# A change to a kernel

A Trainium2 kernel in Tile. Each change is traced through the code before it is run; then its result is given, and at the end why.

## The inputs

From the reference program:

~~~python
D_MODEL = 2048
BATCH = 1
SEQ = 256
DEPTH = 1
CHUNK = 64
Q_BLOCK = 128
N_MIXERS = 3
RMS_EPS = 1e-6
SB_HEADS = 16
SB_HEAD_DIM = D_MODEL // SB_HEADS
HG_HEADS = 16
HG_KEY_DIM = D_MODEL // HG_HEADS
HG_VAL_DIM = D_MODEL // HG_HEADS
HG_WIDTH = HG_HEADS * HG_KEY_DIM
MLA_HEADS = 16
MLA_NOPE = 128
MLA_ROPE = 64
MLA_V = 128
MLA_Q_RANK = 768
MLA_KV_RANK = 512
ROPE_THETA = 10000.0
D_FF = 4 * D_MODEL
LEFT_CHUNKS = 8
BAND = LEFT_CHUNKS + 1
MIX_WIDTH = D_MODEL
ATTN_WIDTH = MIX_WIDTH // 2
POOL_WIDTH = MIX_WIDTH - ATTN_WIDTH
HEAD_DIM = 128
N_HEADS = ATTN_WIDTH // HEAD_DIM
REL_CLIP = 128
POOL_WINDOWS = (2, 4, 8, 16)
N_POOL_GROUPS = len(POOL_WINDOWS)
POOL_GROUP = POOL_WIDTH // N_POOL_GROUPS
IN_WIDTH = 3 * ATTN_WIDTH + POOL_WIDTH
D_FF_2 = 5632
CONV_WIDTH = 3
NORM_EPS = 1e-6
_drawn_inputs = setup_inputs
def setup_inputs(seed=0):
    out = dict(first_inputs(seed))
    for name, value in second_inputs(seed + 1).items():
        if name != "x":
            out[name + "_2"] = value
    return out
def setup_inputs(seed=0):
    import zlib
    import numpy as np
    out = dict(_drawn_inputs(seed))
    spreads = {}
    factors = {'norm_mix': 3.372,
     'norm_mlp': 2.848,
     'pre_mix_g_2': 3.315,
     'rel_bias_2': 4.647,
     'pool_scale_2': 3.78,
     'post_mix_g_2': 3.456,
     'pre_ffn_g_2': 3.311,
     'conv_b_2': 6.974,
     'post_ffn_g_2': 4.804}
    for name, (base, spread) in spreads.items():
        noise = np.random.default_rng([zlib.crc32(name.encode()), seed]).standard_normal(out[name].shape)
        drawn = base * np.exp(spread * noise) if base else spread * noise
        out[name] = __import__('jax').numpy.asarray(drawn.astype(out[name].dtype))
    for name, factor in factors.items():
        out[name] = (out[name] * factor).astype(out[name].dtype)
    return out
~~~

## The kernel

This version passes the check below.

~~~python
from contextlib import ExitStack
import concourse.bass as bass
import concourse.tile as tile
from concourse import mybir
from concourse._compat import with_exitstack
from concourse.masks import make_identity
F32 = mybir.dt.float32
F32R = mybir.dt.float32r
AF = mybir.ActivationFunctionType
ALU = mybir.AluOpType
AX = mybir.AxisListType
P = 128
T = 256
D = 2048
KD = D // P
NC = D // 512
HEADS1 = 16
HEADS2 = 8
NQ = 4
F2 = 5632
FC = 4
FT = F2 // P // FC
FTILES = 2 * FC * FT
EPS = 1e-6
RING = 50
GROUP = 8
BLK = 128
CHUNK = 64
HALVES = (slice(0, 256), slice(256, 512))
class Unit:
    def __init__(self, src, blocks, width, mm, evac):
        self.src = src
        self.blocks = blocks
        self.width = width
        self.mm = mm
        self.evac = evac
        self.acc = None
        self.halves = []
    def w(self, j):
        for a, b, hi, lo in self.halves:
            if a <= j < b:
                s = slice((j - a) * self.width, (j - a + 1) * self.width)
                return hi[:, s], lo[:, s]
        raise IndexError(j)
@with_exitstack
def tile_two_blocks(ctx: ExitStack, tc: tile.TileContext, xT, x_tok, w_q_k, w_v, w_o, w1, w2,
                    w_q_k2, w_u2, w_v2, w_pool, w_o2, w_up, w_down,
                    g_mix, vecs, g_fin, g_post, g_post2, rel, out):
    nc = tc.nc
    V, A, G, PE = nc.vector, nc.scalar, nc.gpsimd, nc.tensor
    const = ctx.enter_context(tc.tile_pool(name="const", bufs=1))
    wp = ctx.enter_context(tc.tile_pool(name="wp", bufs=3))
    ring = ctx.enter_context(tc.tile_pool(name="ring", bufs=RING))
    tmp = ctx.enter_context(tc.tile_pool(name="tmp", bufs=1))
    psa = ctx.enter_context(tc.tile_pool(name="psa", bufs=4, space=bass.MemoryType.PSUM))
    psx = ctx.enter_context(tc.tile_pool(name="psx", bufs=4, space=bass.MemoryType.PSUM))
    def slot(dt, name):
        return ring.tile([P, 512], dt, tag="slot", name=name)
    def t256(name):
        return tmp.tile([P, T], F32, tag="t256", name=name, bufs=10)
    def t384(name):
        return tmp.tile([P, 384], F32, tag="t384", name=name, bufs=6)
    def small(name):
        return tmp.tile([P, 8], F32, tag="small", name=name, bufs=10)
    def rbt(name):
        return tmp.tile([P, T], F32, tag="rb", name=name, bufs=2)
    def aux(name):
        return psx.tile([P, 512], F32, tag="aux", name=name)
    def accum(name):
        return psa.tile([P, 512], F32, tag="acc", name=name)
    units = []
    tasks = {}
    queue = {}
    late = {}
    hurried = set()
    clock = [0]
    st = {}
    def at(step, place, fn):
        tasks.setdefault((step, place), []).append(fn)
    def run(step, place):
        for fn in tasks.pop((step, place), []):
            fn()
    def later(n, fn):
        if st.get("now"):
            fn()
        else:
            queue.setdefault(clock[0] + n, []).append(fn)
    def hold(first, n, step=None, place="A"):
        for k in range(first, first + n):
            late[k] = (first + n if step is None else step, place)
    def hi_copy(dst, src, scale=1.0):
        A.activation(out=dst[:, 0:T], in_=src, func=AF.Copy, scale=scale)
    def lo_copy(dst, src):
        V.tensor_tensor(out=dst[:, T:2 * T], in0=src, in1=dst[:, 0:T].bitcast(F32), op=ALU.subtract)
    def lo_scaled(dst, src, g):
        V.scalar_tensor_tensor(out=dst[:, T:2 * T], in0=src, scalar=g,
                               in1=dst[:, 0:T].bitcast(F32), op0=ALU.mult, op1=ALU.subtract)
    def load(i):
        u = units[i]
        n = u.blocks * u.width
        u.raw = wp.tile([P, 2048], F32, tag="raw", name=f"raw{i}", bufs=3)
        nc.sync.dma_start(out=u.raw[:, 0:n], in_=u.src)
    def halves(i):
        u = units[i]
        b0 = (u.blocks + 1) // 2
        for a, b in ((0, b0), (b0, u.blocks)):
            hi = wp.tile([P, 1024], F32R, tag="hi", name=f"hi{i}_", bufs=6)
            lo = wp.tile([P, 1024], F32R, tag="lo", name=f"lo{i}_", bufs=6)
            u.halves.append((a, b, hi, lo))
            yield a * u.width, b * u.width, hi, lo
    def split(i, eng=V):
        raw = units[i].raw
        for a, b, hi, lo in halves(i):
            hi, lo = hi[:, 0:b - a], lo[:, 0:b - a]
            A.activation(out=hi, in_=raw[:, a:b], func=AF.Copy)
            yield lambda a=a, b=b, hi=hi, lo=lo: eng.tensor_tensor(
                out=lo, in0=raw[:, a:b], in1=hi.bitcast(F32), op=ALU.subtract)
    def block(u, j, op, first, last):
        hi, lo = u.w(j)
        if last:
            PE.matmul(u.acc[:, 0:T], lhsT=lo, rhs=op[:, 0:T], start=False, stop=False)
            PE.matmul(u.acc, lhsT=hi, rhs=op, start=False, stop=True)
        else:
            PE.matmul(u.acc, lhsT=hi, rhs=op, start=first, stop=False)
            PE.matmul(u.acc[:, 0:T], lhsT=lo, rhs=op[:, 0:T], start=False, stop=False)
    def features(u, ops, order=None, part=None):
        order = range(u.blocks) if order is None else order
        a, b = part or (0, len(order))
        n = len(order)
        if a == 0:
            u.acc = accum("acc")
        def lead(k):
            PE.matmul(u.acc, lhsT=u.w(order[k])[0], rhs=ops[order[k]], start=k == 0, stop=k == n - 1)
        def rest(k):
            PE.matmul(u.acc[:, 0:T], lhsT=u.w(order[k])[1], rhs=ops[order[k]][:, 0:T], start=False, stop=False)
        for g in range(a, b, GROUP):
            some = range(g, min(g + GROUP, b))
            for f in ((rest, lead) if b == n and some[-1] == n - 1 and g else (lead, rest)):
                for k in some:
                    f(k)
    def pair(i, ops, order, tail, mid=None, end=None):
        u, v = units[i], units[i + 1]
        n = len(order)
        features(u, ops, order, (0, n - tail))
        if mid:
            mid()
        features(v, ops, order, (0, n - tail))
        features(u, ops, order, (n - tail, n))
        features(v, ops, order, (n - tail, n))
        if end:
            end()
    def keep_warm(n):
        ps = aux("ps_warm")
        for _ in range(n):
            PE.matmul(ps[:, 0:P], lhsT=ones, rhs=ones, start=True, stop=True)
    def nothing(u):
        pass
    def tokens(some, accs, first, last, one_by_one):
        wide = [slice(0, 512)]
        todo = [(n, k, t, c) for n, (u, _) in enumerate(some) for k in range(u.blocks)
                for t in range(2) for c in (HALVES if len(accs) > 2 and t else wide)]
        if one_by_one:
            todo.sort(key=lambda x: (x[2], x[3].start))
        for n, k, t, c in todo:
            u, ops = some[n]
            hi, lo = u.w(k)
            xh = ops[k][:, t * P:(t + 1) * P]
            xl = ops[k][:, T + t * P:T + (t + 1) * P]
            acc = accs[2][:, c] if c.start else accs[t][:, c]
            PE.matmul(acc, lhsT=xh, rhs=hi[:, c], start=first and n == k == 0, stop=False)
            PE.matmul(acc, lhsT=xh, rhs=lo[:, c], start=False, stop=False)
            PE.matmul(acc, lhsT=xl, rhs=hi[:, c], start=False,
                      stop=last and n == len(some) - 1 and k == u.blocks - 1)
    def token_units(srcs, ops, evac, apart=0):
        accs = []
        at_k = 0
        i0, n = len(units), len(srcs)
        def mine(j, at_k):
            u = units[i0 + j]
            return u, [ops[at_k + k] for k in range(u.blocks)]
        for j, (src, nk) in enumerate(srcs):
            def mm(u, j=j, at_k=at_k):
                if j == 0:
                    accs.extend(accum("acc") for _ in range(3 if apart else 2))
                if j < n - apart:
                    tokens([mine(j, at_k)], accs, j == 0, j == n - 1, False)
                elif j == n - apart:
                    ks = [at_k + sum(x[1] for x in srcs[j:m]) for m in range(j, n)]
                    tokens([mine(j + m, k) for m, k in enumerate(ks)], accs, j == 0, True, True)
            def ev(u, j=j):
                if j == n - 1:
                    evac(accs)
            units.append(Unit(src, nk, 512, mm, ev))
            at_k += nk
    def whole(u):
        t = t256("half")
        A.activation(out=t, in_=u.acc[:, T:2 * T], func=AF.Copy)
        return t
    def squares(src, col):
        junk = slot(F32, "junk")[:, 0:src.shape[-1]]
        A.activation(out=junk, in_=src, func=AF.Square, accum_out=col)
    def root(src, dst):
        A.activation(out=dst, in_=src, func=AF.Ln, scale=1.0 / D, bias=eps)
        A.activation(out=dst, in_=dst, func=AF.Exp, scale=-0.5)
    def diag(col):
        dg = t256("diag")
        for t in range(2):
            V.tensor_scalar(out=dg[:, t * P:(t + 1) * P], in0=ident, scalar1=col[:, t:t + 1],
                            scalar2=None, op0=ALU.mult)
        return dg
    def spread(name):
        st[name] = rbt(name)
        ps = aux("ps_rb")
        PE.matmul(ps[:, 0:T], lhsT=ones, rhs=st[name + "_d"], start=True, stop=True)
        A.activation(out=st[name], in_=ps[:, 0:T], func=AF.Copy)
    def column_root(cols, dst):
        v = small("v")
        V.tensor_reduce(out=v[:, 0:1], in_=cols, axis=AX.X, op=ALU.add)
        root(v[:, 0:1], dst)
    def factor_of(c, rb, col):
        for t in range(2):
            column_root(c[:, 4 * t:4 * t + 4], c[:, 8 + t:9 + t])
        st[col] = c[:, 8:10]
        st[rb + "_d"] = diag(st[col])
    def columns(name):
        st[name] = const.tile([P, 16], F32, name=name)
        return st[name]
    resT = {}
    turned = {}
    def turn(n):
        for b in range(2):
            ps = aux("ps_turn")
            for t in range(2):
                for c in range(2):
                    f = 2 * b + c
                    PE.transpose(ps[:, c * T + t * P:c * T + (t + 1) * P],
                                 resT[n, t][:, f * P:(f + 1) * P], ident)
            turned[n, b] = ps
    def operands(ops, n, gain, order=(0, 1, 2, 3)):
        for f in order:
            m = 4 * n + f
            ops[m] = slot(F32R, "a")
            src, g = turned[n, f // 2][:, (f % 2) * T:(f % 2 + 1) * T], gains[gain][:, m:m + 1]
            hi_copy(ops[m], src, g)
            lo_scaled(ops[m], src, g)
    xin = []
    res = []
    def res_of(m):
        return res[m // 2][:, (m % 2) * T:(m % 2 + 1) * T]
    qk = {}
    zz = {}
    A1 = {}
    o1 = {}
    V1 = {}
    def evac_scaled(store, h, part, r):
        def f(u):
            if part == 0:
                store[h] = slot(F32, "qk")
            t = whole(u)
            def by_factor():
                V.tensor_tensor(out=store[h][:, part * T:(part + 1) * T], in0=t, in1=st[r], op=ALU.mult)
            def g():
                V.tensor_tensor(out=t, in0=u.acc[:, 0:T], in1=t, op=ALU.add)
                if r in st:
                    by_factor()
                else:
                    unscaled.append(by_factor)
            later(1, g)
        return f
    unscaled = []
    def scale_some(n):
        for fn in unscaled[0:n]:
            fn()
        del unscaled[0:n]
    def mm_start(u):
        for k, v in enumerate(units[0:4]):
            v.acc = accum("acc") if k < 2 else aux("acc")
        for n in range(4):
            for v in units[0:4]:
                some = range(4 * n, 4 * n + 4)
                for k in some:
                    PE.matmul(v.acc, lhsT=v.w(k)[0], rhs=xin[k], start=k == 0, stop=False)
                for k in some:
                    PE.matmul(v.acc[:, 0:T], lhsT=v.w(k)[1], rhs=xin[k][:, 0:T], start=False, stop=k == KD - 1)
    def mm_spread(rb, ops):
        def f(u):
            features(u, ops, None, (0, KD // 2))
            spread(rb)
            features(u, ops, None, (KD // 2, KD))
        return f
    SPREAD1 = 7
    for h in range(HEADS1):
        for part in range(2):
            i = len(units)
            mm = (mm_start if i == 0 else nothing if i < 4 else
                  mm_spread("rb1", xin) if i == SPREAD1 else (lambda u: features(u, xin)))
            units.append(Unit(w_q_k[h, part], KD, BLK, mm, evac_scaled(qk, h, part, "rb1")))
    for k in range(4):
        hold(k, 1, 4 + k // 3, "ABC"[k % 3])
    for t in range(2):
        at(2 + t, "B", lambda t=t: load_tokens(t))
        for n in range(NC):
            at(5 + t, ("ABCC", "BBCC")[t][n], lambda n=n, t=t: squares(resT[n, t], st["c1"][:, 4 * t + n:4 * t + n + 1]))
    at(4, "B", lambda: load_vectors())
    at(9, "C", lambda: prepare())
    at(SPREAD1, "A", lambda: factor_of(st["c1"], "rb1", "col1"))
    for k in range(4):
        at(SPREAD1 + 1 + k // 3, "ABC"[k % 3], lambda: scale_some(2))
    def sb_scores(h):
        ps = aux("ps_z")
        q, k = qk[h][:, 0:T], qk[h][:, T:2 * T]
        PE.matmul(ps[:, 0:T], lhsT=k[:, 0:P], rhs=q, start=True, stop=True)
        PE.matmul(ps[:, T:T + P], lhsT=k[:, P:T], rhs=q[:, P:T], start=True, stop=True)
        zz[h] = ps
    def later_only(ap, fill):
        d = ap[:, 0:384].rearrange("p (b q) -> p b q", b=3)[:, 0:3:2, :]
        G.affine_select(out=d, in_=d, pattern=[[0, 2], [1, P]], compare_op=ALU.is_gt,
                        fill=fill, base=0, channel_multiplier=-1)
    scale = float(P) ** -0.5
    def sb_chain(h):
        z, e = t384("z"), t384("e")
        V.tensor_scalar(out=z, in0=zz[h][:, 0:384], scalar1=scale, scalar2=None, op0=ALU.mult)
        V.scalar_tensor_tensor(out=e, in0=z, scalar=-1.0, in1=z, op0=ALU.mult, op1=ALU.min)
        zz[h] = (z, e)
        def a():
            A.activation(out=e, in_=e, func=AF.Exp)
            A.activation(out=e, in_=e, func=AF.Ln, bias=1.0)
            later(1, b)
        def b():
            V.scalar_tensor_tensor(out=e, in0=z, scalar=0.0, in1=e, op0=ALU.max, op1=ALU.add)
            later_only(e, 0.0)
            later(1, c)
        def c():
            hi, lo = slot(F32R, "sp_hi"), slot(F32R, "sp_lo")
            A.activation(out=hi[:, 0:384], in_=e, func=AF.Copy)
            zz[h] = (z, e, hi, lo)
            later(1, d)
        def d():
            _, _, hi, lo = zz[h]
            V.tensor_tensor(out=lo[:, 0:384], in0=e, in1=hi[:, 0:384].bitcast(F32), op=ALU.subtract)
        later(1, a)
    def sb_sums(h):
        z, sp, hi, lo = zz[h]
        ps = aux("ps_s")
        PE.matmul(ps[:, 0:384], lhsT=tri, rhs=hi[:, 0:384], start=True, stop=False)
        PE.matmul(ps[:, 0:384], lhsT=tri, rhs=lo[:, 0:384], start=False, stop=False)
        PE.matmul(ps[:, P:T], lhsT=ones, rhs=sp[:, T:384], start=False, stop=True)
        zz[h] = (z, ps)
    def sb_chain_c(h):
        z, ps = zz.pop(h)
        a = slot(F32, "A1")
        V.tensor_tensor(out=z, in0=z, in1=ps[:, 0:384], op=ALU.subtract)
        later_only(z, -1e30)
        A1[h] = a
        later(1, lambda: A.activation(out=a[:, 0:384], in_=z, func=AF.Exp))
    for h in range(HEADS1):
        s = max(2 * h, SPREAD1 - 1 + 3 * h // 2)
        at(s + 2, "E", lambda h=h: sb_scores(h))
        at(s + 3, "A", lambda h=h: sb_chain(h))
        at(s + 4, "E", lambda h=h: sb_sums(h))
        at(s + 5, "A", lambda h=h: sb_chain_c(h))
    def evac_values(vt, c, col):
        def f(accs):
            vt[c] = []
            for t in range(2):
                v = slot(F32, "V")
                A.activation(out=v, in_=accs[t], func=AF.Copy, scale=st[col][:, t:t + 1])
                vt[c].append(v)
        return f
    def attend(h, probs, vt, o):
        c, d = h // 4, (h % 4) * P
        ps = aux("ps_o")
        PE.matmul(ps[:, 0:T], lhsT=vt[c][0][:, d:d + P], rhs=probs[h][:, 0:T], start=True, stop=False)
        PE.matmul(ps[:, P:T], lhsT=vt[c][1][:, d:d + P], rhs=probs[h][:, T:384], start=False, stop=True)
        o[h] = ps
    def attend_out(h, o):
        t, ps = slot(F32R, "o"), o[h]
        hi_copy(t, ps[:, 0:T])
        later(1, lambda: lo_copy(t, ps[:, 0:T]))
        o[h] = t
    BV1 = len(units)
    for c in range(4):
        token_units([(w_v[c, j], 4) for j in range(4)], xin, evac_values(V1, c, "col1"))
    for c in range(3):
        for j in range(4):
            s = BV1 + 4 * c + 4 + j
            at(s, "E", lambda h=4 * c + j: attend(h, A1, V1, o1))
            at(s + 1, "A", lambda h=4 * c + j: attend_out(h, o1))
    a2 = {}
    a4 = {}
    def evac_residual(n, then=None):
        def f(accs):
            for t in range(2):
                V.tensor_tensor(out=resT[n, t], in0=accs[t], in1=resT[n, t], op=ALU.add)
            if then:
                later(1, lambda: then(n))
        return f
    def squares2(n):
        for t in range(2):
            squares(resT[n, t], st["c2"][:, 4 * t + n:4 * t + n + 1])
    BO1 = len(units)
    at(BO1, "A", lambda: columns("c2"))
    for j in range(4):
        at(BO1 + j // 2, "E", lambda h=12 + j: attend(h, A1, V1, o1))
        at(BO1 + j // 2 + 1, "A", lambda h=12 + j: attend_out(h, o1))
    for n in range(NC):
        token_units([(w_o[n, j], 4) for j in range(4)], o1, evac_residual(n, squares2))
        if n < NC - 1:
            at(len(units), "E", lambda n=n: turn(n))
            at(len(units) + 1, "A", lambda n=n: operands(a2, n, "mlp"))
    def last_turn(ops, gain, then):
        def f():
            turn(NC - 1)
            operands(ops, NC - 1, gain)
            then()
        return f
    hid = {}
    def evac_hidden(f):
        def g(u):
            t, w = whole(u), t256("sq_relu")
            def h():
                V.tensor_tensor(out=t, in0=u.acc[:, 0:T], in1=t, op=ALU.add)
                V.scalar_tensor_tensor(out=t, in0=t, scalar=0.0, in1=st["rb2"], op0=ALU.max, op1=ALU.mult)
                later(1, square)
            def square():
                A.activation(out=w, in_=t, func=AF.Square)
                hid[f] = slot(F32R, "hid")
                hi_copy(hid[f], w)
                later(1, lambda: lo_copy(hid[f], w))
            later(1, h)
        return g
    def pairs(first, ops, n, tail, mid=None, end=None):
        def f(m):
            if m == 0:
                return lambda u: pair(first, ops, list(range(n)), tail, mid, end)
            if m == 1:
                return nothing
            return lambda u: features(u, ops)
        hold(first, 2)
        hurried.add(first - 1)
        return f
    def last_sums(n):
        for t in range(2):
            r, w, i = resT[n, t], slot(F32, "w"), 4 * t + n
            st["normed", n, t] = w
            squares(r, st["c3"][:, i:i + 1])
            V.tensor_tensor(out=w, in0=r, in1=bc[n], op=ALU.mult)
            squares(w, st["c4"][:, i:i + 1])
    bc = []
    def broadcast(src):
        bc.clear()
        for n in range(NC):
            t = slot(F32, "gain")
            nc.gpsimd.dma_start(out=t, in_=src[:, n * 512:(n + 1) * 512])
            bc.append(t)
    for q in range(NQ):
        last = q == NQ - 1
        if q == 0:
            mm = pairs(len(units), a2, KD, 4, last_turn(a2, "mlp", lambda: factor_of(st["c2"], "rb2", "col2")),
                       lambda: spread("rb2"))
        else:
            mm = lambda f: (lambda u: features(u, a2))
        for f in range(KD):
            units.append(Unit(w1[q, f], KD, BLK, mm(f), evac_hidden(f)))
        if last:
            at(len(units), "A", lambda: (broadcast(g_fin), columns("c3"), columns("c4")))
        for n in range(NC):
            token_units([(w2[q, n, j], 4) for j in range(4)], hid, evac_residual(n, last_sums if last else None))
            if last and n < NC - 1:
                at(len(units), "E", lambda n=n: turn(n))
                at(len(units) + 1, "A", lambda n=n: operands(a4, n, "both"))
    B2 = len(units)
    def factor34():
        c, s, w = small("col34"), small("s4"), small("w4")
        for t in range(2):
            column_root(st["c3"][:, 4 * t:4 * t + 4], c[:, t:t + 1])
            V.tensor_reduce(out=s[:, t:t + 1], in_=st["c4"][:, 4 * t:4 * t + 4], axis=AX.X, op=ALU.add)
        st["col3"], st["col34"] = c, c[:, 4:6]
        V.tensor_tensor(out=c[:, 2:4], in0=c[:, 0:2], in1=c[:, 0:2], op=ALU.mult)
        V.tensor_tensor(out=w[:, 0:2], in0=s[:, 0:2], in1=c[:, 2:4], op=ALU.mult)
        root(w[:, 0:2], w[:, 2:4])
        V.tensor_tensor(out=c[:, 4:6], in0=c[:, 0:2], in1=w[:, 2:4], op=ALU.mult)
        st["rb34_d"] = diag(c[:, 4:6])
    def normed(n):
        for t in range(2):
            resT[n, t] = st.pop(("normed", n, t))
            A.activation(out=resT[n, t], in_=resT[n, t], func=AF.Copy, scale=st["col3"][:, t:t + 1])
    for n in range(NC):
        at(B2 + 4 + 2 * n, "B", lambda n=n: normed(n))
    qk2 = {}
    ss = {}
    P2 = {}
    o2 = {}
    V2 = {}
    mm = pairs(len(units), a4, KD, 4, last_turn(a4, "both", factor34), lambda: spread("rb34"))
    for h in range(HEADS2):
        for part in range(2):
            units.append(Unit(w_q_k2[h, part], KD, BLK, mm(2 * h + part), evac_scaled(qk2, h, part, "rb34")))
    def ca_scores(h):
        ps = aux("ps_s2")
        q, k = qk2[h][:, 0:T], qk2[h][:, T:2 * T]
        PE.matmul(ps[:, 0:P], lhsT=q[:, 0:P], rhs=k[:, 0:P], start=True, stop=True)
        PE.matmul(ps[:, P:384], lhsT=q[:, P:T], rhs=k, start=True, stop=True)
        b = tmp.tile([P, 384], F32, tag="bias", name="bias", bufs=2)
        nc.sync.dma_start(out=b, in_=rel[h])
        G.memset(b[0:CHUNK, CHUNK:P], -1e30)
        G.memset(b[0:CHUNK, P + 3 * CHUNK:384], -1e30)
        ss[h] = (ps, b)
    tiles = ((0, P), (P, 384))
    def ca_chain(h):
        ps, b = ss[h]
        s, c = t384("s"), small("mx")
        ss[h] = s
        V.scalar_tensor_tensor(out=s, in0=ps[:, 0:384], scalar=scale, in1=b, op0=ALU.mult, op1=ALU.add)
        for n, (x0, x1) in enumerate(tiles):
            V.tensor_reduce(out=c[:, n:n + 1], in_=s[:, x0:x1], axis=AX.X, op=ALU.max, negate=True)
        def e():
            for n, (x0, x1) in enumerate(tiles):
                A.activation(out=s[:, x0:x1], in_=s[:, x0:x1], func=AF.Exp, bias=c[:, n:n + 1],
                             accum_out=c[:, 2 + n:3 + n])
            later(1, f)
        def f():
            V.reciprocal(out=c[:, 4:6], in_=c[:, 2:4])
            for n, (x0, x1) in enumerate(tiles):
                V.tensor_scalar(out=s[:, x0:x1], in0=s[:, x0:x1], scalar1=c[:, 4 + n:5 + n],
                                scalar2=None, op0=ALU.mult)
        later(1, e)
    def ca_turn(h):
        s = ss[h]
        ps = aux("ps_pt")
        for n in range(3):
            PE.transpose(ps[:, n * P:(n + 1) * P], s[:, n * P:(n + 1) * P], ident)
        ss[h] = ps
    def ca_keep(h):
        p = slot(F32, "P2")
        A.activation(out=p[:, 0:384], in_=ss.pop(h)[:, 0:384], func=AF.Copy)
        P2[h] = p
    for h in range(HEADS2):
        s = B2 + max(2 * h, 1)
        at(s + 2, "E", lambda h=h: ca_scores(h))
        at(s + 3, "A", lambda h=h: ca_chain(h))
        at(s + 4, "E", lambda h=h: ca_turn(h))
        at(s + 5, "A", lambda h=h: ca_keep(h))
    BU = len(units)
    pooled = {}
    def counts():
        st["inv"] = []
        for n in range(2):
            iv = slot(F32, "inv")
            for k in range(2):
                w = 2 << (2 * n + k)
                V.memset(iv[:, k * T:(k + 1) * T], 1.0 / w)
                V.tensor_scalar(out=pos[:, 16:32], in0=pos[:, 0:16], scalar1=float(w), scalar2=None, op0=ALU.min)
                V.reciprocal(out=iv[:, k * T:k * T + 16], in_=pos[:, 16:32])
            st["inv"].append(iv)
    at(BU, "C", counts)
    def padded(name):
        return tmp.tile([P, 16 + T], F32, tag="pad", name=name, bufs=3)
    def evac_u(m):
        def f(u):
            g = m // 2
            t, x = whole(u), padded("u")
            G.memset(x[:, 0:16], 0.0)
            def sums():
                V.tensor_tensor(out=t, in0=u.acc[:, 0:T], in1=t, op=ALU.add)
                V.tensor_tensor(out=x[:, 16:16 + T], in0=t, in1=st["rb34"], op=ALU.mult)
                y = padded("y")
                G.tensor_tensor(out=y[:, 2:272], in0=x[:, 2:272], in1=x[:, 1:271], op=ALU.add)
                for k in range(1, g + 1):
                    w, sh = padded("w"), 1 << k
                    G.tensor_tensor(out=w[:, 2 * sh:272], in0=y[:, 2 * sh:272], in1=y[:, sh:272 - sh], op=ALU.add)
                    y = w
                mean = t256("mean")
                G.tensor_tensor(out=mean, in0=y[:, 16:272],
                                in1=st["inv"][g // 2][:, (g % 2) * T:(g % 2 + 1) * T], op=ALU.mult)
                G.tensor_tensor(out=mean, in0=mean, in1=x[:, 16:272], op=ALU.subtract)
                pooled[m] = slot(F32R, "pooled")
                def keep():
                    hi_copy(pooled[m], mean)
                    later(1, lambda: lo_copy(pooled[m], mean))
                later(3, keep)
            later(1, sums)
        return f
    for m in range(8):
        units.append(Unit(w_u2[m], KD, BLK, lambda u: features(u, a4), evac_u(m)))
    BV2 = len(units)
    token_units([(w_v2[0, j], 4) for j in range(4)], a4, evac_values(V2, 0, "col34"))
    def mm_pool(u):
        for g in range(4):
            ps = aux("ps_pool")
            for dt in range(2):
                half = ps[:, dt * T:(dt + 1) * T]
                for kt in range(2):
                    hi, lo = u.w(g * 4 + kt * 2 + dt)
                    op = pooled[2 * g + kt]
                    PE.matmul(half, lhsT=hi, rhs=op[:, 0:T], start=kt == 0, stop=False)
                    PE.matmul(half, lhsT=hi, rhs=op[:, T:2 * T], start=False, stop=False)
                    PE.matmul(half, lhsT=lo, rhs=op[:, 0:T], start=False, stop=kt == 1)
            for dt in range(2):
                m = 2 * g + dt
                half, by = ps[:, dt * T:(dt + 1) * T], gains["pool"][:, m:m + 1]
                o2[8 + m] = slot(F32R, "p")
                hi_copy(o2[8 + m], half, by)
                lo_scaled(o2[8 + m], half, by)
    units.append(Unit(w_pool, 16, BLK, mm_pool, nothing))
    token_units([(w_v2[1, j], 4) for j in range(4)], a4, evac_values(V2, 1, "col34"))
    BO2 = len(units)
    for h in range(8):
        s = BV2 + 4 + h if h < 4 else BO2
        at(s, "E", lambda h=h: attend(h, P2, V2, o2))
        at(s + 1, "A", lambda h=h: attend_out(h, o2))
    class Ordered:
        def __getitem__(self, k):
            return o2[(k + 8) % 16]
    mg = {}
    def evac_o2(n):
        def f(accs):
            if n == 0:
                st["c5"] = const.tile([P, 16], F32, name="c5")
            c = st["c5"]
            for t in range(2):
                mg[n, t] = slot(F32, "m")
                parts = [accs[1][:, HALVES[0]], accs[-1][:, HALVES[1]]]
                if n < NC - 1 or t == 0:
                    squares(accs[t], c[:, 4 * t + n:4 * t + n + 1])
                else:
                    for x, part in enumerate(parts):
                        squares(part, c[:, 7 + x:8 + x])
                if n == NC - 1:
                    column_root(c[:, 4 * t:4 + 5 * t], c[:, 9 + t:10 + t])
                if n == NC - 1 and t == 1:
                    join(2, 0)
                if n < NC - 1 or t == 0:
                    V.tensor_tensor(out=mg[n, t], in0=accs[t], in1=bc[n], op=ALU.mult)
                if n == NC - 1 and t == 0:
                    join(0, 0)
                    join(1, 0)
            st["last_m"] = parts
        return f
    def join(n, t):
        r = resT[n, t]
        V.scalar_tensor_tensor(out=r, in0=mg[n, t], scalar=st["c5"][:, 9 + t:10 + t], in1=r,
                               op0=ALU.mult, op1=ALU.add)
    at(BO2, "A", lambda: broadcast(g_post))
    for n in range(NC):
        token_units([(w_o2[n, j], 4) for j in range(4)], Ordered(), evac_o2(n), 1 if n == NC - 1 else 0)
    BF = len(units)
    a6 = {}
    def mm_first(u):
        three = units[BF:BF + 3]
        parts = split(BF + 2, G)
        c6 = columns("c6")
        def operands6(n):
            operands(a6, n, "ffn", (0, 2, 1, 3))
        def products(n, some):
            for k in (0, 2, 1, 3):
                for v in some:
                    block(v, 4 * n + k, a6[4 * n + k], n == k == 0, n == k == 3)
        for v in three:
            v.acc = accum("acc")
        two, third = three[0:2], three[2:3]
        keep_warm(9)
        join(0, 1)
        turn(0)
        join(1, 1)
        operands6(0)
        turn(1)
        next(parts)()
        products(0, two)
        join(2, 1)
        operands6(1)
        turn(2)
        next(parts)()
        products(1, two)
        for part, half in zip(st["last_m"], HALVES):
            V.tensor_tensor(out=mg[NC - 1, 1][:, half], in0=part, in1=bc[NC - 1][:, half], op=ALU.mult)
        join(3, 0)
        join(3, 1)
        products(0, third)
        operands6(2)
        turn(3)
        products(2, two)
        products(1, third)
        operands6(3)
        products(3, two[0:1])
        products(3, two[1:2])
        products(2, third)
        products(3, third)
        def squares6(n):
            for t in range(2):
                squares(resT[n, t], c6[:, 4 * t + n:4 * t + n + 1])
        for n in range(NC):
            at(BF + 1, "ABCC"[n], lambda n=n: squares6(n))
        at(BF + 2, "A", lambda: factor_of(c6, "rb6", "col6"))
    ff = {}
    gate = {}
    K_TANH = 0.7978845608028654
    def conv(u, n, then):
        t, c = whole(u), t256("c")
        def f():
            V.tensor_tensor(out=t, in0=u.acc[:, 0:T], in1=t, op=ALU.add)
            V.tensor_tensor(out=t, in0=t, in1=st["rb6"], op=ALU.mult)
            later(1, g)
        def g():
            A.activation(out=c, in_=t, func=AF.Identity, bias=cw[:, 4 * n + 3:4 * n + 4],
                         scale=cw[:, 4 * n + 2:4 * n + 3])
            later(1, h)
        def h():
            V.scalar_tensor_tensor(out=c[:, 1:T], in0=t[:, 0:T - 1], scalar=cw[:, 4 * n + 1:4 * n + 2],
                                   in1=c[:, 1:T], op0=ALU.mult, op1=ALU.add)
            V.scalar_tensor_tensor(out=c[:, 2:T], in0=t[:, 0:T - 2], scalar=cw[:, 4 * n:4 * n + 1],
                                   in1=c[:, 2:T], op0=ALU.mult, op1=ALU.add)
            later(1, lambda: then(c))
        later(1, f)
    def evac_gate(n, f):
        def then(c):
            s = t256("s")
            A.activation(out=s, in_=c, func=AF.Square)
            def a():
                V.tensor_scalar(out=s, in0=s, scalar1=0.044715 * K_TANH, scalar2=K_TANH, op0=ALU.mult, op1=ALU.add)
                G.tensor_tensor(out=s, in0=s, in1=c, op=ALU.mult)
                later(1, b)
            def b():
                A.activation(out=s, in_=s, func=AF.Tanh)
                later(1, d)
            def d():
                gate[f] = t256("gate")
                V.scalar_tensor_tensor(out=gate[f], in0=s, scalar=1.0, in1=c, op0=ALU.add, op1=ALU.mult)
            later(1, a)
        return lambda u: conv(u, n, then)
    def evac_up(n, f):
        def then(c):
            G.tensor_tensor(out=c, in0=gate.pop(f), in1=c, op=ALU.mult)
            def keep():
                ff[f] = slot(F32R, "ff")
                hi_copy(ff[f], c)
                later(1, lambda: lo_copy(ff[f], c))
            later(1, keep)
        return lambda u: conv(u, n, then)
    ya = {}
    def evac_down(fc, n):
        def f(accs):
            last = fc == FC - 1
            if last and n == 0:
                st["c7"] = const.tile([P, 16], F32, name="c7")
            if last and n == NC - 1:
                return end(accs)
            for t in range(2):
                if fc == 0:
                    ya[n, t] = slot(F32, "y")
                    A.activation(out=ya[n, t], in_=accs[t], func=AF.Copy)
                    continue
                y = ya[n, t]
                V.tensor_tensor(out=y, in0=accs[t], in1=y, op=ALU.add)
                if last:
                    c = st["c7"]
                    later(1, lambda y=y, t=t: squares(y, c[:, 4 * t + n:4 * t + n + 1]))
                    later(2, lambda y=y: V.tensor_tensor(out=y, in0=y, in1=bc[n], op=ALU.mult))
        return f
    def end(accs):
        c = st["c7"]
        n = NC - 1
        sq = [[c[:, 3:4]], [c[:, 7:8], c[:, 8:9]]]
        factor, known, dg = [c[:, 9:10], c[:, 10:11]], c[:, 11:14], t256("diag")[:, 0:P]
        def more(x, src, dst):
            V.tensor_scalar(out=dst, in0=src, scalar1=1.0 / D, scalar2=known[:, x:x + 1], op0=ALU.mult, op1=ALU.add)
        def raise_to(t, src, x):
            A.activation(out=factor[t], in_=src, func=AF.Ln, scale=1.0 / D, bias=known[:, x:x + 1])
            A.activation(out=factor[t], in_=factor[t], func=AF.Exp, scale=-0.5)
        def add(t, part, acc, col):
            y = ya[n, t][:, part]
            V.tensor_tensor(out=y, in0=acc[:, part], in1=y, op=ALU.add)
            squares(y, col)
        def result(m, t):
            y = ya[m, t]
            V.scalar_tensor_tensor(out=y, in0=y, scalar=factor[t], in1=resT[m, t], op0=ALU.mult, op1=ALU.add)
            store(nc.sync, y, m, t)
        def store(queue, y, m, t):
            queue.dma_start(out=out[t * P:(t + 1) * P, m * 512:(m + 1) * 512], in_=y)
        def gained(t):
            V.tensor_tensor(out=ya[n, t], in0=ya[n, t], in1=bc[n], op=ALU.mult)
        for t in range(2):
            V.tensor_reduce(out=known[:, t:t + 1], in_=c[:, 4 * t:4 * t + 3], axis=AX.X, op=ALU.add)
        V.tensor_scalar(out=known[:, 0:2], in0=known[:, 0:2], scalar1=1.0 / D, scalar2=EPS, op0=ALU.mult, op1=ALU.add)
        add(0, slice(0, 512), accs[0], sq[0][0])
        raise_to(0, sq[0][0], 0)
        gained(0)
        add(1, HALVES[0], accs[1], sq[1][0])
        for m in (1, 2, 3):
            result(m, 0)
        more(1, sq[1][0], known[:, 2:3])
        ps = aux("ps_end")
        PE.matmul(ps, lhsT=ident, rhs=resT[0, 1], start=True, stop=False)
        add(1, HALVES[1], accs[2], sq[1][1])
        result(0, 0)
        raise_to(1, sq[1][1], 2)
        gained(1)
        keep_warm(7)
        V.tensor_scalar(out=dg, in0=ident, scalar1=factor[1], scalar2=None, op0=ALU.mult)
        PE.matmul(ps, lhsT=dg, rhs=ya[0, 1], start=False, stop=True)
        y = slot(F32, "y_end")
        A.activation(out=y, in_=ps, func=AF.Copy)
        store(nc.scalar, y, 0, 1)
        for m in (1, 2, 3):
            result(m, 1)
    nth = 0
    for fc in range(FC):
        for f in range(FT):
            for part in range(2):
                n = part * FC * FT + fc * FT + f
                mm = (mm_first if nth == 0 else nothing if nth < 3 else
                      mm_spread("rb6", a6) if nth == 3 else (lambda u: features(u, a6)))
                units.append(Unit(w_up[n], KD, BLK, mm, (evac_up if part else evac_gate)(n, f)))
                nth += 1
        if fc == FC - 1:
            at(len(units), "A", lambda: broadcast(g_post2))
            at(len(units) + 6, "A", lambda: A.preload_act_table_set("natural_log_exp_and_others"))
        for n in range(NC):
            w = w_down[fc, n]
            token_units([(w[:, a * 512:min(a + 4, FT) * 512], min(4, FT - a)) for a in range(0, FT, 4)],
                        ff, evac_down(fc, n), 2 if fc == FC - 1 and n == NC - 1 else 0)
    for n in range(4):
        hold(BF + n, 1, BF + 3 + n % 2, "C")
    gains = {}
    with tc.manual_schedule():
        g1 = const.tile([P, KD], F32, name="g1")
        A.dma_start(out=g1, in_=g_mix)
        for n in range(KD // 2):
            res.append(slot(F32, "res"))
        early = [[slot(F32, "raw0") for n in range(4)] for i in range(2)]
        for i in range(2, 5):
            units[i].raw = wp.tile([P, 2048], F32, tag="raw", name=f"raw{i}", bufs=3)
        ones = const.tile([P, P], F32, name="ones")
        V.memset(ones, 1.0)
        keep_warm(9)
        A.preload_act_table_set("natural_log_exp_and_others")
        def first_raw(i, n):
            return early[i][n] if i < 2 else units[i].raw[:, n * 512:(n + 1) * 512]
        for n in range(4):
            for m in range(4):
                if m < 2:
                    x = 2 * n + m
                    nc.sync.dma_start(out=res[x], in_=xT[:, x * 512:(x + 1) * 512])
                nc.sync.dma_start(out=first_raw(m, n), in_=units[m].src[:, n * 512:(n + 1) * 512])
        nc.sync.dma_start(out=units[4].raw, in_=units[4].src)
        columns("c1")
        vec = const.tile([P, 4 * KD + 8 + 4 * FTILES], F32, name="vec")
        for n, nm in enumerate(("mlp", "fin", "pre", "ffn")):
            gains[nm] = vec[:, n * KD:(n + 1) * KD]
        gains["mix"], gains["pool"] = g1, vec[:, 4 * KD:4 * KD + 8]
        cw = vec[:, 4 * KD + 8:4 * KD + 8 + 4 * FTILES]
        ident = const.tile([P, P], F32, name="ident")
        tri = const.tile([P, P], F32R, name="tri")
        tri32 = slot(F32, "tri32")[:, 0:P]
        eps = const.tile([P, 1], F32, name="eps")
        pos = const.tile([P, 32], F32, name="pos")
        posi = const.tile([P, 16], mybir.dt.int32, name="posi")
        both = const.tile([P, KD], F32, name="both")
        make_identity(nc, ident)
        G.memset(eps, EPS)
        G.affine_select(out=tri32, in_=ones, pattern=[[-1, P]], compare_op=ALU.is_ge, fill=0.0,
                        base=0, channel_multiplier=1)
        V.tensor_copy(out=tri, in_=tri32)
        G.iota(posi, pattern=[[1, 16]], base=1, channel_multiplier=0)
        for i in range(3):
            list(halves(i))
        for n in range(4):
            units[3].halves.append((4 * n, 4 * n + 4, slot(F32R, "hi3"), slot(F32R, "lo3")))
        def first_split(i, n):
            part = slice(0, 512) if i == 3 else slice((n % 2) * 512, (n % 2 + 1) * 512)
            _, _, hi, lo = units[i].halves[n if i == 3 else n // 2]
            A.activation(out=hi[:, part], in_=first_raw(i, n), func=AF.Copy)
            V.tensor_tensor(out=lo[:, part], in0=first_raw(i, n), in1=hi[:, part].bitcast(F32), op=ALU.subtract)
        for n in range(4):
            for k in range(4 * n, 4 * n + 4):
                x = slot(F32R, "xin")
                hi_copy(x, res_of(k), g1[:, k:k + 1])
                lo_scaled(x, res_of(k), g1[:, k:k + 1])
                xin.append(x)
                for i in ((0,), (), (), (1, 2, 3))[k % 4]:
                    first_split(i, n)
        gains["both"] = both
        def load_tokens(t):
            for n in range(NC):
                resT[n, t] = slot(F32, "resT")
                nc.sync.dma_start(out=resT[n, t], in_=x_tok[t * P:(t + 1) * P, n * 512:(n + 1) * 512])
        def load_vectors():
            nc.sync.dma_start(out=vec, in_=vecs)
        def prepare():
            up = cw[:, 2 * FTILES:4 * FTILES]
            V.tensor_scalar(out=up, in0=up, scalar1=0.5, scalar2=None, op0=ALU.mult)
            V.tensor_copy(out=pos[:, 0:16], in_=posi)
            V.tensor_tensor(out=both, in0=gains["fin"], in1=gains["pre"], op=ALU.mult)
        n = len(units)
        rest = None
        for i, u in enumerate(units):
            parts = iter(()) if i < 2 or i + 2 >= n or i + 2 == BF + 2 else split(i + 2)
            for p, place in enumerate("ABC"):
                clock[0] = 100 + 3 * i + p
                if rest:
                    rest()
                for fn in queue.pop(clock[0], []):
                    fn()
                for k in range(max(0, i - 4), i):
                    if late.get(k, (k + 1, "A")) == (i, place):
                        st["now"] = k in hurried
                        units[k].evac(units[k])
                        st["now"] = False
                run(i, place)
                if p == 0 and 1 < i < n - 3:
                    load(i + 3)
                rest = next(parts, None)
            u.mm(u)
            run(i, "E")
        units[n - 1].evac(units[n - 1])
def _blocks(w, kt, nt):
    return w.reshape(kt, P, nt, P).transpose(2, 1, 0, 3)
def _rows(w, kt, nc):
    return w.reshape(4, kt // 4, P, nc, 512).transpose(3, 0, 2, 1, 4)
def _gain(g):
    return g.reshape(-1, P).T
def kernel(**inputs):
    import numpy as np
    import concourse.bacc as bacc
    from concourse.bass_utils import run_bass_kernel_spmd as launch
    a = {k: np.asarray(v) for k, v in inputs.items()}
    x = a["x"][0]
    wq = a["sb_w_qkv"][0]
    wi = a["w_in_2"][0]
    aw = D // 2
    w2 = a["mlp_w2"][0].reshape(NQ, D, D)
    wo2 = a["w_o_2"][0]
    rb = a["rel_bias_2"][0]
    conv = np.concatenate([a["conv_w_2"][0], a["conv_b_2"][0][None]], 0)
    conv = conv.reshape(4, FTILES, P).transpose(2, 1, 0).reshape(P, -1)
    q, k = np.arange(P)[:, None], np.arange(T)[None, :]
    far = np.clip(np.concatenate([q - k[:, 0:P], q + P - k], 1), -128, 128) + 128
    arrays = {
        "xT": x.T.reshape(KD, P, T).transpose(1, 0, 2),
        "x_tok": x,
        "w_q_k": np.stack([_blocks(wq[:, 0:D], KD, 16), _blocks(wq[:, D:2 * D], KD, 16)], 1),
        "w_v": _rows(wq[:, 2 * D:], KD, 4),
        "w_o": _rows(a["sb_w_o"][0], KD, NC),
        "w1": _blocks(a["mlp_w1"][0], KD, 64).reshape(NQ, KD, P, KD, P),
        "w2": np.stack([_rows(w2[q], KD, NC) for q in range(NQ)]),
        "w_q_k2": np.stack([_blocks(wi[:, 0:aw], KD, 8), _blocks(wi[:, aw:2 * aw], KD, 8)], 1),
        "w_u2": _blocks(wi[:, 3 * aw:], KD, 8),
        "w_v2": _rows(wi[:, 2 * aw:3 * aw], KD, 2),
        "w_pool": a["pool_w_2"][0].reshape(4, 2, P, 256).transpose(2, 0, 1, 3),
        "w_o2": _rows(np.concatenate([wo2[aw:], wo2[:aw]], 0), KD, NC),
        "w_up": _blocks(a["w_up_2"][0], KD, FTILES),
        "w_down": a["w_down_2"][0].reshape(FC, FT, P, NC, 512).transpose(0, 3, 2, 1, 4),
        "g_mix": _gain(a["norm_mix"][0]),
        "vecs": np.concatenate([_gain(a["norm_mlp"][0]), _gain(a["final_norm"]), _gain(a["pre_mix_g_2"][0]),
                                _gain(a["pre_ffn_g_2"][0]), _gain(a["pool_scale_2"].reshape(-1)), conv], 1),
        "g_fin": np.broadcast_to(a["final_norm"], (P, D)),
        "g_post": np.broadcast_to(a["post_mix_g_2"][0], (P, D)),
        "g_post2": np.broadcast_to(a["post_ffn_g_2"][0], (P, D)),
        "rel": rb[:, far],
    }
    flat = {"xT": 0, "w_q_k": 2, "w_v": 2, "w_o": 2, "w1": 2, "w2": 3, "w_q_k2": 2, "w_u2": 1, "w_v2": 2,
            "w_pool": 0, "w_o2": 2, "w_up": 1, "w_down": 2}
    for name, lead in flat.items():
        w = arrays[name]
        arrays[name] = w.reshape(*w.shape[:lead], P, -1)
    arrays = {"in_" + k: np.ascontiguousarray(v) for k, v in arrays.items()}
    nc = bacc.Bacc("TRN2", target_bir_lowering=False, num_devices=1)
    args = [nc.dram_tensor(k, v.shape, mybir.dt.from_np(v.dtype), kind="ExternalInput").ap()
            for k, v in arrays.items()]
    out = nc.dram_tensor("out", (T, D), F32, kind="ExternalOutput").ap()
    with tile.TileContext(nc) as tc:
        tile_two_blocks(tc, *args, out)
    r = launch(nc, [arrays], core_ids=[0])
    return r.results[0]["out"].reshape(1, T, D)
~~~

## The check

Each version is built for the chip and then run in the instruction-level simulator with its race detector on. The run must end, and the outputs must be finite and agree with the reference within bounds. A version can fail by a data race, a semaphore race, a deadlock, NaN or inf, wrong values, a read of memory that it has not written, or a refusal by the build. The simulator fills memory that was never written with NaN and refuses most reads of bytes that still belong to an earlier tile. Tile gives a tile its slot at its first write; tiles of one tag take their slots in the order in which the code first writes them, while other ready work may be reordered; a deadlock over slots is found when the kernel is built.

## Change 1, to the kernel above

~~~diff
--- before.py
+++ after.py
@@ -628,8 +628,6 @@
                         squares(part, c[:, 7 + x:8 + x])
                 if n == NC - 1:
                     column_root(c[:, 4 * t:4 + 5 * t], c[:, 9 + t:10 + t])
-                if n == NC - 1 and t == 1:
-                    join(2, 0)
                 if n < NC - 1 or t == 0:
                     V.tensor_tensor(out=mg[n, t], in0=accs[t], in1=bc[n], op=ALU.mult)
                 if n == NC - 1 and t == 0:
@@ -637,9 +635,9 @@
                     join(1, 0)
             st["last_m"] = parts
         return f
-    def join(n, t):
-        r = resT[n, t]
-        V.scalar_tensor_tensor(out=r, in0=mg[n, t], scalar=st["c5"][:, 9 + t:10 + t], in1=r,
+    def join(n, t, part=slice(0, 512)):
+        r = resT[n, t][:, part]
+        V.scalar_tensor_tensor(out=r, in0=mg[n, t][:, part], scalar=st["c5"][:, 9 + t:10 + t], in1=r,
                                op0=ALU.mult, op1=ALU.add)
     at(BO2, "A", lambda: broadcast(g_post))
     for n in range(NC):
@@ -652,21 +650,38 @@
         c6 = columns("c6")
         def operands6(n):
             operands(a6, n, "ffn", (0, 2, 1, 3))
-        def products(n, some):
-            for k in (0, 2, 1, 3):
+        def products(n, some, ks=(0, 2, 1, 3)):
+            for k in ks:
+                m = 4 * n + k
                 for v in some:
-                    block(v, 4 * n + k, a6[4 * n + k], n == k == 0, n == k == 3)
+                    PE.matmul(v.acc, lhsT=v.w(m)[0], rhs=a6[m], start=m == 0, stop=False)
+                for v in some:
+                    PE.matmul(v.acc[:, 0:T], lhsT=v.w(m)[1], rhs=a6[m][:, 0:T], start=False, stop=m == KD - 1)
+        def turn_one(n, b, t):
+            if (n, b) not in turned_now:
+                turned_now[n, b] = turned[n, b] = aux("ps_turn")
+            ps = turned[n, b]
+            for c in range(2):
+                f = 2 * b + c
+                PE.transpose(ps[:, c * T + t * P:c * T + (t + 1) * P], resT[n, t][:, f * P:(f + 1) * P], ident)
+        turned_now = {}
         for v in three:
             v.acc = accum("acc")
         two, third = three[0:2], three[2:3]
-        keep_warm(9)
-        join(0, 1)
-        turn(0)
+        for b in range(2):
+            turn_one(0, b, 0)
+        keep_warm(6)
+        for b, half in enumerate(HALVES):
+            join(0, 1, half)
+            turn_one(0, b, 1)
+        join(2, 0)
+        operands(a6, 0, "ffn", (0, 2))
         join(1, 1)
-        operands6(0)
+        operands(a6, 0, "ffn", (1, 3))
+        products(0, two, (0, 2))
         turn(1)
         next(parts)()
-        products(0, two)
+        products(0, two, (1, 3))
         join(2, 1)
         operands6(1)
         turn(2)
~~~

### Trace

1. The hunks.
- Hunk 1: `join(2, 0)` leaves `evac_o2`; it touches `resT[2, 0]`, `mg[2, 0]` and `c5[:, 9]`.
- Hunk 2: `join` gains `part`, a column slice of `resT[n, t]` and `mg[n, t]`, default 0:512.
- Hunk 3a: `products` takes `ks` and issues its matmuls directly instead of through `block`; `start=m == 0` on the hi matmul, `stop=m == KD - 1` on the lo matmul; touches three `acc` tiles of `psa`, `hi`/`lo` weights, `a6[m]`.
- Hunk 3b: new `turn_one(n, b, t)`; one `aux` tile per `b`, two transposes per call.
- Hunk 3c: new opening order of `mm_first`: transposes of t=0, `keep_warm(6)`, half joins, `join(2, 0)`, split `operands` and `products` for n=0.

2. Is every join still made once? For t=0: `join(0, 0)` and `join(1, 0)` stay in `evac_o2` under `n == NC - 1 and t == 0`; `join(2, 0)` now sits in `mm_first`; `join(3, 0)` is unchanged. For t=1: `join(0, 1, half)` for 0:256 and 256:512 covers all 512 columns once; `join(1, 1)`, `join(2, 1)`, `join(3, 1)` once each. Eight tiles, eight full joins.

3. Who writes what the joins read? The unit BF-1 is not in `late`, so its evac runs at step BF, place "A", ahead of `u.mm(u)` for BF. There `column_root(c[:, 4 * t:4 + 5 * t], c[:, 9 + t:10 + t])` writes `c5[:, 9]` and `c5[:, 10]`. `mg[2, 0]` and `mg[0, 1]` were written in the evacs of n=2 and n=0 by `V.tensor_tensor(out=mg[n, t], ...)`. The first reader of the joined `resT[2, 0]` is `turn(2)`, well after the new `join(2, 0)`; `squares6` is queued at BF+1. The operands of `join(0, 1, half)` are fp32 SBUF slices [128, 256] starting at partition 0, legal on VectorE.

4. `turn_one` by hand. (0,0,0): a new `aux` tile, since `turned_now` is empty, which also replaces any stale `turned[0, 0]`; f=0 to columns 0:128, f=1 to 256:384, from `resT[0, 0]` columns 0:256. (0,1,0): second tile, f=2,3, same columns, source 256:512. `resT[0, 0]` was joined in the evac. Then b=0: `join(0, 1, 0:256)`, and (0,0,1) reads `resT[0, 1][:, 0:128]` and `[:, 128:256]`, writing 128:256 and 384:512. b=1: join of 256:512, reads f=2,3 = columns 256:512. Each transpose reads only the half just joined, and both tiles end fully written. `turned_now` is bound before the first call.

5. Do transposes disturb each other in a bank? The Trainium skill, "PSUM — Partial Sum Buffer", states that the first-matmul flag clears written-bits over the bank, not data, and that four transposes packed in one bank are fine because nothing accumulates. `keep_warm` writes its own `aux` tile; two live tiles never share a bank. Nothing is lost.

6. `aux` slots, bufs=4. Writes in order: T00, T01, warm, then `turn(1)` T10, T11, then `turn(2)` T20, T21, `turn(3)` T30, T31. Warm has only TensorE writers and frees at once. T00 and T01 are freed by `operands(a6, 0, ...)`: f=0,1 read T00, f=2,3 read T01, so both need the (1, 3) call. `turn(1)` finds two slots beside T00 and T01. `turn(2)` needs T00, T01 freed: the (1, 3) operands come earlier in the code and depend on no later TensorE work. `turn(3)` needs T10, T11, freed by `operands6(1)`, earlier. No cycle.

7. `operands` reads: f=0 is `turned[0, 0][:, 0:256]`, f=2 `turned[0, 1][:, 0:256]`, f=1 and 3 the 256:512 halves; all after the four `turn_one` calls. `hi_copy` on ScalarE and `lo_scaled` on VectorE read the same bank, and Tile serialises same-bank pairs of two engines. `a6[0]`, `a6[2]` exist before `products(0, two, (0, 2))`, `a6[1]`, `a6[3]` before `(1, 3)`.

8. `acc` slots, bufs=4. The last o2 unit holds three accs. `accs[0]` is read by `squares` and the `mg[3, 0]` multiply in the evac and is freed there. `accs[1]` and `accs[2]` are read last by the `st["last_m"]` loop. First writes: acc of BF and BF+1 at `products(0, two, (0, 2))`, taking the fourth slot and the slot of `accs[0]`. The third acc is first written at `products(0, third)`, after the `last_m` loop. The count is 2+2, then 3. It closes.

9. Accumulation order. For `two`: m = 0,2,1,3, 4,6,5,7, 8,10,9,11, 12,14,13,15; `third` the same. m=0 is first, its hi matmul has `start=True` and writes all 512 columns; each acc has its own bank, so the start of BF+1 clears nothing of BF. All 16 blocks get one hi and one lo matmul: hi·x_hi + lo·x_hi in 0:256, hi·x_lo in 256:512, the same terms as `block`.

10. The stop flag. Old: `n == k == 3` fired at m=15 (n=3, k=3), on the full-width hi matmul. New: the stop is on the lo matmul at m=15, the last write to that acc, covering 0:256 only. Does the read of `u.acc[:, T:2 * T]` in `whole` meet an open group? The same skill page states that the last-matmul flag has no observable effect on hardware; the values are the sums either way. No matmul follows the stop on that acc, so nothing accumulates into a closed group. `mm_start` carries the identical line `stop=k == KD - 1` on `v.acc[:, 0:T]`, followed by `whole`, which is consistent with the hardware rule.

11. Weights. `v.w(m)` for BF and BF+1 were split at steps BF-2 and BF-1. For BF+2, `parts = split(BF + 2, G)`; both `next(parts)()` calls precede `products(0, third)`. `hi`/`lo` bufs=6: BF-1 holds two until its matmuls end, BF and BF+1 four; the halves of BF+2 take the slots of BF-1, whose matmuls precede `mm_first`. No wait on later work.

12. Ring slots. The order of first writes of `a6` is 0,2,1,3 as before. `mg[2, 0]` lives a little longer: until before the first `a6` write, since `join(2, 0)` precedes `operands`. Between the old and new place the ring writes are the `mg[3, 1]` allocation (first written later) and nothing else, so the peak of 50 is untouched. `mg[1, 1]` is freed by `join(1, 1)` after `a6[0]`, `a6[2]` are written, where before it was freed ahead of them; it is gone before `a6[1]`, so the later, higher peak at `a6[3]` and beyond is the same. Each count during the interval: old after `a6[3]` = base−1+4, new peak before = base+2. Lower.

13. Semaphores: none is written by hand; the removed `join` and `turn(0)` take only Tile-made waits with them.

14. Weighing. No fault was found. The riskiest new access is the transpose of `resT[0, 1]` half by half, closed by `join(0, 1, half)` directly before `turn_one(0, b, 1)` with matching columns; next is the half-width stop, which `mm_start` in the passing kernel has too. The forecast is a pass.

Verdict before the run: it passes the check (chance of passing: 90 in 100).

### Result

The version passed the check. It also gave the right result on a Trainium2 chip.

## Why change 1 passed

A near version deadlocked:

~~~text
DeadlockException: Deadlock detected!
Tile raw246_12051 (needed by I-12052, InstDMACopy from kernel.py::102) is waiting for a slot of tag 'raw' of pool 'wp' (bufs=3); all of that tag's slots are held by raw243_11737, raw244_11802, raw245_12018.
Tile ps_warm_11820 (needed by I-11821, InstMatmult from kernel.py::155) is waiting for a slot of tag 'aux' of pool 'psx' (bufs=4); all of that tag's slots are held by ps_turn_11808, ps_turn_11811, ps_turn_11814, ps_turn_11817.
If the tiles on a line above must be live at the same time, raise bufs= for their tag or give some of them another tag.
  line 988, in kernel: with tile.TileContext(nc) as tc:
~~~

From that version to this one:

~~~diff
--- before.py
+++ after.py
@@ -669,8 +669,7 @@
             v.acc = accum("acc")
         two, third = three[0:2], three[2:3]
-        for n in range(2):
-            for b in range(2):
-                turn_one(n, b, 0)
-        keep_warm(4)
+        for b in range(2):
+            turn_one(0, b, 0)
+        keep_warm(6)
         for b, half in enumerate(HALVES):
             join(0, 1, half)
@@ -681,6 +680,5 @@
         operands(a6, 0, "ffn", (1, 3))
         products(0, two, (0, 2))
-        for b in range(2):
-            turn_one(1, b, 1)
+        turn(1)
         next(parts)()
         products(0, two, (1, 3))
~~~

The tight spot is tag `aux` of `psx`, bufs=4. `turn_one` leaves a tile half written: `operands` can read it, and so free it, only after the t=1 transposes, which the code writes after `keep_warm`. The line that keeps this safe is `for b in range(2): turn_one(0, b, 0)`. It takes two slots, leaving a third for `ps_warm`; `turn(1)` comes later, with the warm tile released.

The near version ran `for n in range(2)` around that loop and took four slots. The message shows `ps_warm_11820`, needed by I-11821, waiting on `ps_turn_11808`, `ps_turn_11811`, `ps_turn_11814`, `ps_turn_11817`. Tiles of one tag are first written in code order, and the Trainium skill, "TensorE: Matmul & The Clock Gate", states that matmuls stay in program order. In this code, traced under `tc.manual_schedule()`, where each engine issues its instructions in the order written, the t=1 transposes stand behind the warm matmul, `operands` waits for them, and no slot frees. The count comes from the code. The t=1 transposes are not first writes, so the rule on tags alone does not hold them back; the deadlock shows that Tile kept them behind the warm matmul in this code, which is traced under `tc.manual_schedule()`. The `raw246_12051` line is likely downstream: the held raw tiles wait for their splits behind the stalled work.

Tile found this while building, so no program reached a chip. The original kernel calls `keep_warm(9)` before `turn(0)`, with no half-written tile live.

The trace in hindsight. The forecast was right. Step 6 decided it: two turn tiles, then the warm tile, within bufs=4. It gave the right count but did not say that the warm tile needs its slot while both turn tiles are unfinished, the margin the near version lost.

Step 12 is false in "the peak of 50 is untouched": 50 is `RING`, the slot count, and no peak was counted. Its "old after `a6[3]` = base−1+4" is true with the base taken after `mg[0, 1]` and `mg[2, 0]` are freed, which happens before the first `a6` write in both versions; counting those two with `mg[1, 1]`, both versions stand at −3+4 there. The step also misplaces the `mg[3, 1]` allocation: `mg[n, t] = slot(F32, "m")` stands before the old `join(2, 0)`, and no ring tile is first written between the old and the new place. The pass settles the ring count.

Step 10 leaned on `mm_start`; the pass and the chip result settle the half-width stop.

To carry over. When, in code traced under `tc.manual_schedule()`, a change writes PSUM tiles in parts on TensorE and another tile of the same tag is first written by TensorE between the parts, count the unfinished tiles at that write: they must number fewer than `bufs`, since none can be freed until the later TensorE writes run, and these stand behind that write.
